# Two-layer sequence trunk: an attention layer, then a gated linear recurrence layer

A Trainium2 kernel in Tile, and a series of changes to it. Each change is traced through the code, then its result is given.

The kernel normalises 1152 tokens of width 1024, runs an attention layer with gated outputs, and then a layer with a short convolution, tanh gates and a first-order recurrence in both directions. Each token projection is built from three FP32R products of high and low halves, which TensorE accumulates in PSUM and ScalarE or VectorE evacuate. In the second layer the dictionary `ev` assigns convolution, gates, square root, scan and final product to positions between and after the 48 projection units. Large tiles share 20 `slab` slots and small ones 72 `mini` slots. Data dependencies on tiles order the engines, and `act` adds edges so that each table load stands between the activations of the old set and those of the new one.

## The inputs

The reference program's inputs, by name, type and shape:

~~~text
x_prompt: float32 [1, 128, 1024]
x_sample: float32 [1, 1024, 1024]
state_hgrn: float32 [1, 1, 2, 4, 128, 128]
cache_na_k: float32 [1, 1, 8, 128, 64]
cache_na_v: float32 [1, 1, 8, 128, 64]
state_rglru: float32 [1, 1, 2, 1024]
c: float32 [1, 1024]
c_ctx: float32 [1024]
norm_gain: float32 [2, 1024]
w_mod: float32 [2, 1024, 3072]
b_mod: float32 [2, 3072]
w_in_even: float32 [1, 1024, 4608]
w_out_even: float32 [1, 1024, 1024]
hgrn_lb_logits: float32 [2, 2, 512]
hgrn_out_gain: float32 [1, 4, 128]
na_rel_bias: float32 [1, 8, 15, 31]
w_in_odd: float32 [1, 1024, 2048]
w_out_odd: float32 [1, 1024, 1024]
conv_w: float32 [1, 4, 1024]
conv_b: float32 [1, 1024]
rg_gate_w: float32 [1, 2, 2, 8, 128, 128]
rg_gate_b: float32 [1, 2, 2, 1024]
rg_lambda: float32 [1, 2, 1024]
final_gain: float32 [1024]
~~~

## The kernel

This version passes the check below. Parts that the changes do not touch are left out, as marked.

~~~python
from contextlib import ExitStack
import concourse.bass as bass
import concourse.tile as tile
from concourse import mybir
from concourse._compat import with_exitstack
F32 = mybir.dt.float32
F32R = mybir.dt.float32r
BF = mybir.dt.bfloat16
I32 = mybir.dt.int32
AF = mybir.ActivationFunctionType
OP = mybir.AluOpType
AX = mybir.AxisListType
D = 1024
T = 1152
NCH = 3
CW = 384
EPS = 1e-6
SLAB = 1160
SM = {}
_o = 0
for _n, _w in (("cond", 16), ("ng", 16), ("logit", 16), ("ogain", 4), ("convw", 32), ("convb", 8),
               ("gateb", 32), ("lam", 16), ("s0", 16)):
    SM[_n] = (_o, _o + _w)
    _o += _w
NSM = _o
@with_exitstack
def trunk_kernel(ctx: ExitStack, tc: tile.TileContext, x, wm0, wm, bmr, wfe, wv, woe, wfo, woo, rgw, sm, st0,
                 kct, vcd, bias, msk, amask, cst, fg, y_out, ost, ok, ov, orl):
    nc = tc.nc
    const = ctx.enter_context(tc.tile_pool(name="const", bufs=1))
    mp = ctx.enter_context(tc.tile_pool(name="minis", bufs=72))
    sp = ctx.enter_context(tc.tile_pool(name="slabs", bufs=20))
    pp = ctx.enter_context(tc.tile_pool(name="psum", bufs=1, space=bass.MemoryType.PSUM))
    dp = ctx.enter_context(tc.tile_pool(name="scratch", bufs=1, space=bass.MemoryType.DRAM))
    V, A, G, PE = nc.vector, nc.scalar, nc.gpsimd, nc.tensor
    def mini(name, dt=F32):
        return mp.tile([128, CW], dt, name=name, tag="mini")
    def slab(name, shape=(128, T), dt=F32):
        return sp.tile(list(shape), dt, name=name, tag="slab")
    PB = {"mm": 3, "a": 2, "b": 2, "o": 1}
    def psum(tag, shape=(128, 512)):
        return pp.tile(list(shape), F32, name="ps_" + tag, tag=tag, bufs=PB[tag])
    def load(out, in_):
        return nc.sync.dma_start(out=out, in_=in_)
    def store(out, in_):
        return nc.sync.dma_start(out=out, in_=in_)
    chain = {"load": None, "set": None, "users": []}
    SETS = {AF.Sigmoid: (2,), AF.Exp: (6, 0), AF.Ln: (6,), AF.Tanh: (0,), AF.Sqrt: (3,)}
    def after(i, names):
        for n in names:
            tc.add_manual_dep(i, n, mybir.DependencyInfo(
                mybir.DependencyClass.NoSync, mybir.DependencyReason.DATA), reason="table order")
    def act(out, in_, func, **kw):
        if func in SETS and chain["set"] not in SETS[func]:
            ld = mybir.InstLoadActFuncSet(name=nc.get_next_instruction_name(), engine=nc.scalar.engine,
                                          act_func_set_id=SETS[func][0], ins=[], outs=[])
            nc.scalar.add_instruction(ld)
            after(ld, chain["users"])
            chain.update(load=ld.name, set=SETS[func][0], users=[])
        i = A.activation(out, in_, func, **kw)
        if func in SETS:
            after(i.ins, [chain["load"]])
            chain["users"].append(i.ins.name)
        return i
    smt = const.tile([128, NSM], F32, name="smt")
    load(smt, sm)
    cs = const.tile([128, 128], F32, name="cs")
    load(cs, cst)
    ident = cs
    am = const.tile([128, 256], I32, name="am")
    scm = const.tile([128, CW], BF, name="scm")
    epst = const.tile([128, 1], F32, name="epst")
    nhalf = const.tile([128, 1], F32, name="nhalf")
    vbc = const.tile([128, 512], F32, name="vbc")
    condS = const.tile([128, 8, 32], F32, name="condS")
    modA = [const.tile([128, 8, 2], F32, name=f"modA{l}") for l in range(2)]
    modB = [const.tile([128, 8, 2], F32, name=f"modB{l}") for l in range(2)]
    lbt = const.tile([128, 8], F32, name="lbt")
    oml = const.tile([128, 8], F32, name="oml")
    rgc = const.tile([128, 16], F32, name="rgc")
    nrgc = const.tile([128, 16], F32, name="nrgc")
    hgb = const.tile([128, 32], F32, name="hgb")
    rgfin = const.tile([128, 16], F32, name="rgfin")
    gate_d = dp.tile([2, 2, 1024], F32, name="gate_d")
    x1_d = dp.tile([9, 128, 1024], F32, name="x1_d")
    vb_d = dp.tile([8, 128, 512], F32, name="vb_d")
    def smc(n, i=None, j=None):
        a, b = SM[n]
        if i is None:
            return smt[:, a:b]
        return smt[:, a + i:a + (i + 1 if j is None else j)]
    V.memset(epst, EPS)
    V.memset(nhalf, -0.5)
# ... lines 94 to 96 left out
    csig = const.tile([128, 16], F32, name="csig")
    act(csig, smc("cond"), AF.Sigmoid)
    V.tensor_tensor(condS[:, :, 0:2], csig.rearrange("p (k c) -> p k c", c=2),
                    smc("cond").rearrange("p (k c) -> p k c", c=2), OP.mult)
    lg = smc("logit").rearrange("p (d w h) -> p d w h", d=2, w=2)
    t8 = [const.tile([128, 2, 4], F32, name=f"t8{i}") for i in range(3)]
    V.tensor_tensor(t8[0], lg[:, :, 0], lg[:, :, 1], OP.max)
    V.tensor_tensor(t8[1], lg[:, :, 0], t8[0], OP.subtract)
    V.tensor_tensor(t8[2], lg[:, :, 1], t8[0], OP.subtract)
    act(t8[1], t8[1], AF.Exp)
    act(t8[2], t8[2], AF.Exp)
    V.tensor_tensor(t8[0], t8[1], t8[2], OP.add)
    V.reciprocal(t8[0], t8[0])
    V.tensor_tensor(lbt.rearrange("p (d h) -> p d h", d=2), t8[1], t8[0], OP.mult)
    V.tensor_scalar(oml, lbt, -1.0, 1.0, OP.mult, OP.add)
    sp_t = [const.tile([128, 16], F32, name=f"sp{i}") for i in range(4)]
    lam = smc("lam")
    V.tensor_scalar(sp_t[0], lam, -1.0, None, OP.mult)
    V.tensor_tensor(sp_t[1], lam, sp_t[0], OP.max)
    act(sp_t[1], sp_t[1], AF.Exp, scale=-1.0)
    V.tensor_scalar(sp_t[2], sp_t[1], 2.0, None, OP.add)
    V.reciprocal(sp_t[2], sp_t[2])
    V.tensor_tensor(sp_t[1], sp_t[1], sp_t[2], OP.mult)
    V.tensor_tensor(sp_t[2], sp_t[1], sp_t[1], OP.mult)
    V.memset(sp_t[3], 1.0 / 17)
    for n in (15, 13, 11, 9, 7, 5, 3, 1):
        V.tensor_tensor(sp_t[3], sp_t[3], sp_t[2], OP.mult)
        V.tensor_scalar(sp_t[3], sp_t[3], 1.0 / n, None, OP.add)
    V.tensor_tensor(sp_t[3], sp_t[3], sp_t[1], OP.mult)
    V.tensor_scalar(sp_t[3], sp_t[3], 2.0, None, OP.mult)
    V.tensor_scalar(sp_t[0], sp_t[0], 0.0, None, OP.max)
    V.tensor_tensor(sp_t[3], sp_t[3], sp_t[0], OP.add)
    V.tensor_scalar(rgc, sp_t[3], 4.0, None, OP.mult)
    V.tensor_scalar(nrgc, sp_t[3], -4.0, None, OP.mult)
    V.tensor_scalar(hgb, smc("gateb"), 0.5, None, OP.mult)
    ORD1 = [0, 1, 2, 3]
    for j in range(4):
        ORD1 += [8 + j, 4 + j]
    ORD1 += [12, 13, 14, 15]
    wsrc = [wfe[i] for i in range(4)] + [wv[0, 0, 0], wv[0, 0, 1]] + [wfe[i] for i in range(4, 8)] \
        + [wv[0, 1, 0], wv[0, 1, 1]] \
        + [wfe[i] for i in range(8, 16)] + [wv[1, b, kh] for b in range(2) for kh in range(2)] \
        + [wfe[i] for i in range(16, 28)] + [woe[k] for k in range(8)] + [wfo[i] for i in ORD1] \
        + [woo[k] for k in range(8)]
    IVA = (4, 10)
    IH = (0, 6, 12, 16)
    IVB, IP, IWE, IFO, IWO = 20, 24, 36, 44, 60
    raw, split = {}, {}
    wstate = {"l": 0, "s": 0}
    def w_load(upto):
        while wstate["l"] <= min(upto, len(wsrc) - 1):
            i = wstate["l"]
            raw[i] = slab("wraw", (128, 1024))
            s = wsrc[i]
            load(raw[i], s.rearrange("p k n -> p (k n)") if len(s.shape) == 3 else s)
            wstate["l"] += 1
    def do_split(r, name, lo_eng=None):
        n = r.shape[1]
        hi, lo = slab(name + "h", (128, n), F32R), slab(name + "l", (128, n), F32R)
        act(hi, r, AF.Copy)
        (lo_eng or G).tensor_tensor(lo, r, hi.bitcast(F32), OP.subtract)
        return hi, lo
    def w_split(upto, lo_eng=None):
        w_load(upto)
        while wstate["s"] <= min(upto, len(wsrc) - 1):
            i = wstate["s"]
            split[i] = do_split(raw.pop(i), "w", lo_eng)
            wstate["s"] += 1
    def w_get(i, la_load, la_split):
        w_split(i)
        w_split(i + la_split)
        w_load(i + la_load)
        return split[i]
    rows = {}
    def mod_load(g, ks):
        for k in ks:
            for hf in range(2):
                t = slab("wm", (128, 1024))
                load(t, wm[g - 1, k, :, hf * 1024:(hf + 1) * 1024])
                rows[g, k, hf] = t
    def mod_row(g):
        t = slab("bmrow", (128, 512))
        ap = bass.AP(tensor=bmr.tensor, offset=bmr.offset + g * 2048, ap=[[512, 4], [0, 32], [1, 512]])
        load(t, ap)
        return t
    def mod_mm(g, ps, ks):
        for k in ks:
            for b in range(4):
                PE.matmul(ps[32 * b:32 * b + 32, :], condS[:, k, :],
                          rows[g, k, b // 2][:, (b % 2) * 512:(b % 2 + 1) * 512],
                          start=(k == 0), stop=(k == 7), skip_group_check=True)
    def mod_evac(g, ps, bm):
        R = slab("modR", (128, 512))
        V.tensor_tensor(R, ps, bm, OP.add)
        return R
    def mod_feat(R, tag):
        pt = psum(tag)
        for j in range(4):
            PE.transpose(pt[:, j * 128:(j + 1) * 128], R[:, j * 128:(j + 1) * 128], ident)
        return pt.rearrange("p (j g c) -> p g j c", j=4, c=32)
    def set_B(l, ptv, g0):
        V.tensor_copy(modB[l].rearrange("p (g j) c -> p g j c", g=2), ptv[:, g0:g0 + 2, :, 0:2])
    def set_A(l, ptv, g0):
        gn = smc("ng", 8 * l, 8 * l + 8).rearrange("p (g j) -> p g j", g=2)
        for g in range(2):
            V.scalar_tensor_tensor(modA[l].rearrange("p (g j) c -> p g j c", g=2)[:, g], ptv[:, g0 + g, :, 0:2],
                                   1.0, gn[:, g][:, :, None].to_broadcast([128, 4, 2]), op0=OP.add, op1=OP.mult)
    def gate_rows(l, R, g0):
        for b in range(2):
            store(gate_d[l, :, b * 512:(b + 1) * 512], R[32 * (g0 + b):32 * (g0 + b) + 2, :])
    hT = {}
    def stats(xt, junk, cuts=(0, D)):
        ss = const.tile([128, 6], F32, name="ss", bufs=4)
        for i, (p, q) in enumerate(zip(cuts, cuts[1:])):
            act(junk[:, p:q], xt[:, p:q], AF.Square, scale=1.0 / 32, accum_out=ss[:, i:i + 1])
            if i == 0:
                V.tensor_scalar(ss[:, 4:5], ss[:, 0:1], EPS, None, OP.add)
            else:
                V.tensor_tensor(ss[:, 4:5], ss[:, 4:5], ss[:, i:i + 1], OP.add)
        G.tensor_tensor(ss[:, 5:6], ss[:, 4:5], nhalf, OP.pow)
        return ss[:, 5:6]
    def norm_tile(xt, junk=None, cuts=(0, D)):
        rs = stats(xt, slab("junk", (128, 1024)) if junk is None else junk, cuts)
        out = []
        for a in (0, 384, 768):
            n = min(384, D - a)
            t = mini("xn")[:, 0:n]
            V.tensor_scalar(t, xt[:, a:a + n], rs, None, OP.mult)
            out.append(t)
        return out
    def to_hT(l, c, k, xn, tag, lo_eng=None):
        pt = psum(tag)
        for i in range(3):
            PE.transpose(pt[:, i * 128:(i + 1) * 128], xn[i][k // 3][:, (k % 3) * 128:(k % 3 + 1) * 128], ident)
        tmp = mini("htmp")
        segs = [(0, 128, 0), (128, CW, 1)] if c == 0 else [(0, CW, 1)]
        for a, b, cd in segs:
            V.tensor_scalar(tmp[:, a:b], pt[:, a:b], modA[l][:, k, cd:cd + 1], modB[l][:, k, cd:cd + 1],
                            OP.mult, OP.add)
        hi, lo = mini("hTh", F32R), mini("hTl", F32R)
        act(hi, tmp, AF.Copy)
        (lo_eng or G).tensor_tensor(lo, tmp, hi.bitcast(F32), OP.subtract)
        hT[k, c] = (hi, lo)
    def to_hT2(l, c, ks, xn, tag):
        pts = {}
        for k in ks:
            pts[k] = psum(tag)
            for i in range(3):
                PE.transpose(pts[k][:, i * 128:(i + 1) * 128], xn[i][k // 3][:, (k % 3) * 128:(k % 3 + 1) * 128],
                             ident)
        tmp = {k: mini("htmp") for k in ks}
        segs = [(0, 128, 0), (128, CW, 1)] if c == 0 else [(0, CW, 1)]
        for k in ks:
            for a, b, cd in segs:
                V.tensor_scalar(tmp[k][:, a:b], pts[k][:, a:b], modA[l][:, k, cd:cd + 1], modB[l][:, k, cd:cd + 1],
                                OP.mult, OP.add)
        for k in ks:
            hT[k, c] = (mini("hTh", F32R), mini("hTl", F32R))
            act(hT[k, c][0], tmp[k], AF.Copy)
        for k in ks:
            V.tensor_tensor(hT[k, c][1], tmp[k], hT[k, c][0].bitcast(F32), OP.subtract)
    ucount = [0]
    def mm_f(o, i, c, k):
        wh, wl = split[i]
        hh, hl = hT[k, c]
        w1, w2 = wh[:, k * 128:(k + 1) * 128], wl[:, k * 128:(k + 1) * 128]
        PE.matmul(o, w1, hh, start=(k == 0), stop=False)
        PE.matmul(o, w1, hl, start=False, stop=False)
        PE.matmul(o, w2, hh, start=False, stop=(k == 7))
    def unit_f(i, c, tag=None):
        ucount[0] += 1
        ps = psum(tag or ("o" if i >= IFO and ucount[0] % 4 == 0 else "mm"))
        o = ps[:, :CW]
        for k in range(8):
            mm_f(o, i, c, k)
        return o
    def unit_v(i, t):
        ps = psum("mm")
        o = ps[:, :256]
        c, tt = divmod(t, 3)
        for k in range(8):
            hh, hl = hT[k, c]
            hh, hl = hh[:, tt * 128:(tt + 1) * 128], hl[:, tt * 128:(tt + 1) * 128]
            wh, wl = split[i + k // 4]
            w1, w2 = wh[:, (k % 4) * 256:(k % 4 + 1) * 256], wl[:, (k % 4) * 256:(k % 4 + 1) * 256]
            PE.matmul(o, hh, w1, start=(k == 0), stop=False)
            PE.matmul(o, hh, w2, start=False, stop=False)
            PE.matmul(o, hl, w1, start=False, stop=(k == 7))
        return o
    agenda = {}
    clock = {"u": 0}
    def at(u, f, *a):
        agenda.setdefault(u, []).append((f, a))
    def tick():
        u = clock["u"]
        for f, a in agenda.pop(u, []):
            f(*a)
        clock["u"] = u + 1
    va = {}
    yT = {}
    HQ, HS, HK = {}, {}, {}
    def gate_evac(key, o, twice=False):
        t = mini("yT")
        if twice:
            act(t, o, AF.Tanh, scale=0.5)
            V.scalar_tensor_tensor(t, t, 1.0, o, op0=OP.add, op1=OP.mult)
        else:
            act(t, o, AF.Sigmoid)
            V.tensor_tensor(t, o, t, OP.mult)
        yT[key] = t
    def head_evac(h, n, c, o):
        if n == 0:
            HQ[h, c] = mini("q")
            act(HQ[h, c], o, AF.Copy)
        elif n < 3:
            if (h, n - 1) not in HS:
                HS[h, n - 1] = slab("s")
            act(HS[h, n - 1][:, c * CW:(c + 1) * CW], o, AF.Sigmoid)
            HK[h, n - 1, c] = mini("kp")
            act(HK[h, n - 1, c], o, AF.Sigmoid, scale=-1.0)
        else:
            gate_evac((h, c), o)
    bm0 = mod_row(0)
    xs = {}
    def x_load(ts):
        for t in ts:
            xs[t] = slab("xt", (128, 1024))
            load(xs[t], x[t])
    def mod0_load(jj):
        for kk in range(4):
            rows[jj, kk] = slab("wm", (128, 1024))
            load(rows[jj, kk], wm0[jj, :, kk * 1024:(kk + 1) * 1024])
# ... lines 329 to 337 left out
    for jj in range(4):
# ... lines 339 to 348 left out
        R = mini("modR0")[:, 0:128]
# ... lines 350 to 408 left out
    HC, HA, HT, HP, HAT, HEX, HO = {}, {}, {}, {}, {}, {}, {}
    def ew1(h, d):
# ... lines 411 to 418 left out
        anc = const.tile([128, 18], F32, name="anc", bufs=2)
        ex = const.tile([128, 28], F32, name="ex", bufs=4)
# ... lines 421 to 435 left out
    def ew1x(h, d):
        s, ex = HA[h, d], HEX[h, d]
        C = slab("eb")
        act(C, s, AF.Exp)
        act(s, s, AF.Exp, scale=-1.0)
        act(ex[:, 0:19], ex[:, 0:19], AF.Exp)
        HC[h, d] = C
# ... lines 443 to 463 left out
    def qt(h, d, c, r, n=128):
        if d == 0:
            return HC[h, 0][:, c * CW + r * n:c * CW + (r + 1) * n]
        return HQ[h, c][:, r * n:(r + 1) * n]
# ... lines 468 to 496 left out
    def ew3(h, d):
        a, ex, f = HA[h, d], HEX[h, d], d
        a3 = a.rearrange("p (t s) -> p t s", s=128)
        G.tensor_tensor(a3, a3, ex[:, 1 - f:18:2, None].to_broadcast([128, 9, 128]), OP.mult)
        for c in range(3):
            qv = HC[h, 0][:, c * CW:(c + 1) * CW] if d == 0 else HQ[h, c]
            q4 = qv.rearrange("p (t e s) -> p t e s", e=2, s=64)[:, :, 1 - f, :]
            V.tensor_tensor(q4, q4, ex[:, 6 * c + f:6 * c + 6:2, None].to_broadcast([128, 3, 64]), OP.mult)
    def ktrans(h, d):
        a = HA.pop((h, d))
        kt = slab("kt", (128, 9, 128))
        for t0, n in ((0, 4), (4, 4), (8, 1)):
            pb = psum("b")
            for t in range(n):
                PE.transpose(pb[:, t * 128:(t + 1) * 128], a[:, (t0 + t) * 128:(t0 + t + 1) * 128], ident)
            act(kt[:, t0:t0 + n, :].rearrange("p t d -> p (t d)"), pb[:, :n * 128], AF.Copy)
        HT[h, d] = kt
    def kv(h, d, gi):
        seq = [0] + (list(range(1, 8)) if d == 0 else list(range(8, 1, -1)))
        if gi == 0:
# ... lines 517 to 535 left out
    def o_chunk(h, c):
# ... lines 537 to 545 left out
        ss = const.tile([128, 8], F32, name="oss", bufs=3)
# ... lines 547 to 554 left out
    def o_trans(h, c):
        on = HO.pop((h, c))
        pt = psum("a")
        for r in range(3):
            z = slice(r * 128, (r + 1) * 128)
            PE.transpose(pt[:, z], on[:, z], ident)
        V.scalar_tensor_tensor(yT[h, c], pt[:, :CW], smc("ogain", h), yT[h, c], op0=OP.mult, op1=OP.mult)
    def o_done(h, c):
        if c == 2:
            for d in range(2):
                HP.pop((h, d))
                HEX.pop((h, d))
            HC.pop((h, 0))
            HAT.pop((h, 0))
            va.pop(h)
            for cc in range(3):
                HQ.pop((h, cc))
    def s0_load(h):
        for d in range(2):
            S0[h, d] = mini("st0")[:, 0:128]
            load(S0[h, d], st0[:, d * 4 + h, :])
    STEP = [0, 1, 3, 4, 7, 9, 10, 11, 13, 15, 17, 20, 21, 21]
    def head(h, first=None):
        i0 = IH[h]
        U = clock["u"] + (15 if h == 0 else 12)
# ... lines 580 to 609 left out
    BS = (0, 8, 24, 32)
    def vb_unit(b, t):
        o = unit_v(IVB + 2 * b, t)
        if t == 0:
            dst = vbc[:, b * 256:(b + 1) * 256]
        else:
            if (t - 1) // 2 not in vbt:
                vbt[(t - 1) // 2] = slab("vbt", (128, 2, 512))
            dst = vbt[(t - 1) // 2][:, (t - 1) % 2, b * 256:(b + 1) * 256]
        with tc.high_priority(200):
            act(dst, o, AF.Copy)
        tick()
    def band_copy(Rg):
        src = vbt.pop(Rg)
        store(vb_d[2 * Rg:2 * Rg + 2].rearrange("t p f -> p t f"), src)
        v0 = vb_d[2 * Rg]
        for jp in range(2):
            t = slab("vband", (128, 2, 512))
            vband[Rg, jp] = t
            for jj in range(2):
                load(t[:, jj, :], bass.AP(tensor=v0.tensor, offset=v0.offset + BS[2 * jp + jj] * 512,
                                          ap=[[64 * 512, 4], [512, 32], [1, 512]]))
# ... lines 632 to 643 left out
    def mod_step(g, k):
# ... lines 645 to 653 left out
        if k == 7:
            R = mod_evac(g, mst["ps"], mod_row(g))
# ... lines 656 to 662 left out
    def rows_of(c):
        out, o0, end = [], 128 if c == 0 else 0, CW
        while o0 < end:
            r = (c * CW + o0 - 128) // 64
            n = min(8 - r % 8, (end - o0) // 64)
            out.append((o0, r, n))
            o0 += n * 64
        return out
    def q_evac(dst, o, c):
        if c == 0:
            act(dst[:, 0:128], o[:, 0:128], AF.Copy, scale=-0.125)
        qv = dst[:, 128:T].rearrange("p (h j r c) -> p h r j c", h=2, j=4, r=8)
        for o0, r, n in rows_of(c):
            act(qv[:, r // 8, 8 - r % 8 - n:8 - r % 8][:, ::-1], o[:, o0:o0 + n * 64].rearrange("p (r j c) -> p r j c", r=n, j=4),
                         AF.Copy, scale=-0.125)
    kc_t, vc_t, mkt = [], [], []
    nbm = {}
    def cache_load():
        for p in range(4):
            t = mini("kc")[:, 0:128]
            load(t, kct[:, p, :])
            kc_t.append(t)
        for b in range(2):
            t = mini("vc")[:, 0:256]
            load(t, vcd[:, b * 256:(b + 1) * 256])
            vc_t.append(t)
    def mask_load():
        for v in range(6):
            t = mini("mkt")
            load(t, msk[v])
            mkt.append(t)
    def bias_load(p):
        for hf in range(2):
            for j in range(3):
                for h in (2 * p, 2 * p + 1):
                    t = mini("bT")
                    s0 = 4 if hf == 0 else 0
                    ap = bass.AP(tensor=bias.tensor, offset=bias.offset + h * 35328 + j * 736 + s0 * 32,
                                 ap=[[32, 8], [2208, 16], [1, 384]])
                    load(t, ap)
                    n = mini("nbm")
                    (V if p == 0 and h else G).tensor_tensor(n, mkt[hf * 3 + j], t, OP.subtract)
                    nbm[h, hf, j] = n
# ... lines 706 to 709 left out
    JT = (0, 1, 1, 2)
    aR, aP, aPT, aO = {}, {}, {}, {}
    def grid(apx, e):
        return apx[64 * e:64 * e + 64, 128:T].rearrange("p (r c) -> p r c", c=64)
    def a_score(i):
        p, hf, j = items[i]
        P = slab("P", (128, 2, 512))
        nm = const.tile([128, 8], F32, name="nm", bufs=3)
        if hf >= 0:
            S = [psum("mm"), psum("o" if i % 2 else "mm")]
# ... lines 720 to 736 left out
        else:
            S = [psum("mm"), psum("o" if i % 2 else "mm")]
# ... lines 739 to 741 left out
            for e in range(2):
                s_ = S[e][:, 0:128]
                V.tensor_reduce(nm[:, 4 * e + 1:4 * e + 2], s_, AX.X, OP.min)
                act(P[:, e, 0:128], s_, AF.Exp, scale=-1.0, bias=nm[:, 4 * e + 1:4 * e + 2],
                             accum_out=nm[:, 4 * e + 2:4 * e + 3])
                V.reciprocal(nm[:, 4 * e + 3:4 * e + 4], nm[:, 4 * e + 2:4 * e + 3])
# ... lines 748 to 751 left out
    def a_trans(i):
        p, hf, j = items[i]
        P = aP.pop(i)
        PT = slab("PT", (128, 2, 512))
        n = 4 if hf >= 0 else 1
        for e in range(2):
            pt = psum("a")
            for a in range(n):
                PE.transpose(pt[:, a * 128:(a + 1) * 128], P[:, e, a * 128:(a + 1) * 128], ident)
            act(PT[:, e, :n * 128], pt[:, :n * 128], AF.Copy)
        aPT[i] = PT
    def a_pv(i):
        p, hf, j = items[i]
        PT = aPT.pop(i)
        if hf >= 0:
            if j == 0:
                aO[p, hf] = psum("b")
            o = aO[p, hf][:, j * 128:(j + 1) * 128]
            for a in range(4):
                for e in range(2):
                    cc = slice((2 * p + e) * 64, (2 * p + e) * 64 + 64)
                    lv = vband[a + hf, j // 2][:, j % 2, cc] if a < 3 else vc_t[p // 2][:, ((2 * p + e) % 4) * 64:((2 * p + e) % 4) * 64 + 64]
                    PE.matmul(o[64 * e:64 * e + 64, :], lv, PT[:, e, a * 128:(a + 1) * 128], start=(a == 0),
                              stop=(a == 3), skip_group_check=True)
            if j == 3:
                ov4 = aO.pop((p, hf)).rearrange("p (j r c) -> p j r c", j=4, r=8)
                for c in range(3):
                    for o0, r, n in rows_of(c):
                        if r // 8 == hf:
                            yv = yT[4 + p, c][:, o0:o0 + n * 64].rearrange("p (r j c) -> p j r c", r=n, j=4)
                            V.tensor_tensor(yv, ov4[:, :, 8 - r % 8 - n:8 - r % 8, :][:, :, ::-1], yv, OP.mult)
        else:
            o = psum("b")
            for e in range(2):
                cc = slice((2 * p + e) * 64, (2 * p + e) * 64 + 64)
                PE.matmul(o[64 * e:64 * e + 64, 0:128], vbc[:, cc], PT[:, e, 0:128], start=True, stop=True,
                          skip_group_check=True)
            V.tensor_tensor(yT[4 + p, 0][:, 0:128], o[:, 0:128], yT[4 + p, 0][:, 0:128], OP.mult)
    U = clock["u"]
    at(U + 2, mod_load, 1, [0])
# ... lines 792 to 794 left out
    for p in range(4):
        for n in range(3):
            i = IP + 3 * p + n
            w_get(i, 0, 1 if i + 1 < IWE else 0)
            if n < 2:
                dst = slab("kq")
                (ak, aq)[n][p] = dst
            for c in range(3):
                o = unit_f(i, c, (None, "a", "b")[c] if p == 3 and n == 2 else None)
                tick()
                z = slice(c * CW, (c + 1) * CW)
                if n == 0:
                    act(dst[:, z], o, AF.Copy)
                elif n == 1:
                    q_evac(dst, o, c)
                else:
                    gate_evac((4 + p, c), o, True)
                    if p == 3:
                        for k in range(8):
# ... lines 814 to 818 left out
            if n == 0:
                store(ok[p], dst[:, 0:128])
            split.pop(i)
    while agenda:
# ... lines 823 to 839 left out
    def y_split(c, ks=range(8)):
        for k in ks:
            yv = yT.pop((k, c))
            hi, lo = mini("yh", F32R), mini("yl", F32R)
            act(hi, yv, AF.Copy)
            V.tensor_tensor(lo, yv, hi.bitcast(F32), OP.subtract)
            ysp[k, c] = (hi, lo)
    YS0, YS1, HT1 = (1, 3), (0, 3), (3, 7)
    HALVES = (0, 512, 1024)
    def out_tiles(i0, ts, last=8, cuts=HALVES):
        ps = {t: [psum("o" if n == 1 and p else "mm") for p in cuts[:-1]] for n, t in enumerate(ts)}
        for ks in (range(last), range(last, 8)):
            for t in ts:
                c, tt = divmod(t, 3)
                z = slice(tt * 128, (tt + 1) * 128)
                for o, p, q in zip(ps[t], cuts, cuts[1:]):
                    for k in ks:
                        yh, yl = ysp[k, c]
                        wh, wl = split[i0 + k]
                        PE.matmul(o[:, :q - p], yh[:, z], wh[:, p:q], start=(k == 0), stop=False)
                        PE.matmul(o[:, :q - p], yh[:, z], wl[:, p:q], start=False, stop=False)
                        PE.matmul(o[:, :q - p], yl[:, z], wh[:, p:q], start=False, stop=(k == 7))
        return ps
    def resid(ps, gt, xt, cuts=HALVES):
        r = slab("res", (128, 1024))
        for o, p, q in zip(ps, cuts, cuts[1:]):
            V.tensor_tensor(r[:, p:q], o[:, :q - p], gt[:, p:q], OP.mult)
            V.tensor_tensor(xt[:, p:q], xt[:, p:q], r[:, p:q], OP.add)
        return r
    def gate_tile(l, cd):
        t = slab("gate", (128, 1024))
        src = gate_d[l, cd]
        load(t, bass.AP(tensor=src.tensor, offset=src.offset, ap=[[0, 128], [1, 1024]]))
        return t
# ... lines 874 to 877 left out
    for t in range(9):
        xt = slab("xt", (128, 1024))
        load(xt, x[t])
        ps = out_tiles(IWE, [t])[t]
        r = resid(ps, gt, xt)
        if t == 0:
            gt = gate_tile(0, 1)
        store(x1_d[t], xt)
        xn[t] = norm_tile(xt, r, HALVES)
        if t in YS0:
            y_split(1 + YS0.index(t))
        if t in HT1:
            c = HT1.index(t)
            for k in range(8):
                to_hT(1, c, k, [xn[3 * c + i] for i in range(3)], "b")
    for i in range(8):
        split.pop(IWE + i)
    gt = None
    gw = {}
    def gw_get(h):
        r = slab("gwr", (128, 512))
        load(r, rgw[h].rearrange("p g n -> p (g n)"))
        t = slab("gw", (128, 2, 512), F32R)
        hi, lo = t[:, 0], t[:, 1]
        act(hi, r, AF.Copy)
        G.tensor_tensor(lo, r, hi.bitcast(F32), OP.subtract)
        gw[h] = (hi, lo)
    XP, XC, XS, GR, GI, RH = {}, {}, {}, {}, {}, {}
    def xc_of(j, a, b):
        o = 0 if b <= 128 else 3
        return XC[j][:, a + o:b + o]
    def conv(j):
        xp = XP.pop(j)
        acc = slab("xc", (128, 1155))
        w = [smc("convw", 4 * j + i) for i in range(4)]
        V.tensor_scalar(acc, xp[:, 0:1155], w[0], smc("convb", j), OP.mult, OP.add)
        for i in (1, 2, 3):
            V.scalar_tensor_tensor(acc, xp[:, i:i + 1155], w[i], acc, op0=OP.mult, op1=OP.add)
        hi, lo = slab("xch", dt=F32R), slab("xcl", dt=F32R)
        XC[j], XS[j] = acc, (hi, lo)
        for a, b in ((0, 128), (128, T)):
            act(hi[:, a:b], xc_of(j, a, b), AF.Copy)
        for a, b in ((0, 128), (128, T)):
            V.tensor_tensor(lo[:, a:b], xc_of(j, a, b), hi[:, a:b].bitcast(F32), OP.subtract)
    def gates(j, d):
        hi, lo = XS[j]
        wh, wl = gw[j]
        GR[j, d] = slab("gr")
        dst = [mini("yT") for c in range(3)] if d == 0 or j < 6 else None
        if d == 0:
            for c in range(3):
                yT[j, c] = dst[c]
        else:
            if dst is None:
                gi = slab("gi")
                dst = [gi[:, c * CW:(c + 1) * CW] for c in range(3)]
            GI[j] = dst
        for c in range(3):
            z = slice(c * CW, (c + 1) * CW)
            for q in range(2):
                g = 2 * d + q
                ps = psum(("a", "b")[q])
                o = ps[:, :CW]
                n = slice(g * 128, (g + 1) * 128)
                PE.matmul(o, wh[:, n], hi[:, z], start=True, stop=False)
                PE.matmul(o, wh[:, n], lo[:, z], start=False, stop=False)
                PE.matmul(o, wl[:, n], hi[:, z], start=False, stop=True)
                i = (d * 2 + q) * 8 + j
                act(GR[j, d][:, z] if q == 0 else dst[c], o, AF.Tanh, scale=0.5, bias=hgb[:, i:i + 1])
        if d == 1:
            XS.pop(j)
            gw.pop(j)
    RT = {}
    def rg_exp(j, d):
        r = GR[j, d]
        t = RT[j, d] = slab("rt")
        ci = slice(d * 8 + j, d * 8 + j + 1)
        act(t, r, AF.Tanh, scale=rgc[:, ci], bias=rgc[:, ci])
        act(r, r, AF.Exp, scale=nrgc[:, ci], bias=nrgc[:, ci])
        t2 = slab("ra")
        if d:
            act(t2, r, AF.Square)
        else:
            G.tensor_tensor(t2, r, r, OP.mult)
        V.scalar_tensor_tensor(t, t2, 1.0, t, op0=OP.add, op1=OP.mult)
    def rg_sqrt(j, d):
        act(RT[j, d], RT[j, d], AF.Sqrt, scale=0.25)
    def rg_scan(j, d):
        a, r = GR.pop((j, d)), RT.pop((j, d))
        ci = d * 8 + j
        s0c = smc("s0", ci)
        us = [yT[j, c] for c in range(3)] if d == 0 else GI.pop(j)
        segs = ((0, 0, 128), (0, 128, CW), (1, CW, 2 * CW), (2, 2 * CW, T))
        for c, x0, x1 in segs:
            u = us[c][:, x0 - c * CW:x1 - c * CW]
            V.scalar_tensor_tensor(u, u, 1.0, xc_of(j, x0, x1), op0=OP.add, op1=OP.mult)
        for c in range(3):
            G.tensor_tensor(us[c], us[c], r[:, c * CW:(c + 1) * CW], OP.mult)
        prev = {0: 0.0, 128: s0c} if d == 0 else {128: 0.0, T: s0c}
        for c, x0, x1 in segs[::-1] if d else segs:
            u, av = us[c][:, x0 - c * CW:x1 - c * CW], a[:, x0:x1]
            st = prev.get(x1 if d else x0)
            if st is None:
                st = us[c + 1][:, 0:1] if d else us[c - 1][:, CW - 1:CW]
            if d:
                u, av = u[:, ::-1], av[:, ::-1]
            V.tensor_tensor_scan(u, av, u, st, OP.mult, OP.add)
        V.tensor_copy(rgfin[:, ci:ci + 1], us[0][:, 0:1] if d else us[0][:, 127:128])
        if d:
            XC.pop(j)
            for c in range(3):
                V.tensor_tensor(yT[j, c], yT[j, c], us[c], OP.add)
    POS1 = {n: IFO + i for i, n in enumerate(ORD1)}
    def xb_unit(j, c):
        if j not in XP:
            XP[j] = slab("xp", (128, SLAB))
            V.memset(XP[j][:, 0:2], 0.0)
            V.memset(XP[j][:, 130:133], 0.0)
            V.memset(XP[j][:, 1157:1158], 0.0)
        w_get(POS1[j], 3, 3)
        o = unit_f(POS1[j], c)
        if c == 0:
            act(XP[j][:, 2:130], o[:, 0:128], AF.Copy)
            act(XP[j][:, 133:389], o[:, 128:CW], AF.Copy)
        else:
            act(XP[j][:, 5 + c * CW:5 + (c + 1) * CW], o, AF.Copy)
        if c == 2:
            split.pop(POS1[j])
    SG = {}
    def g_unit(j, c):
        w_get(POS1[8 + j], 3, 3)
        if j not in SG:
            SG[j] = slab("sg")
        o = unit_f(POS1[8 + j], c)
        sg = SG[j][:, c * CW:(c + 1) * CW]
        act(sg, o, AF.Tanh, scale=0.5)
        V.scalar_tensor_tensor(sg, sg, 1.0, o, op0=OP.add, op1=OP.mult)
        if c == 2:
            split.pop(POS1[8 + j])
    def y_fin(j):
        for c in range(3):
            V.scalar_tensor_tensor(yT[j, c], yT[j, c], 0.5, SG[j][:, c * CW:(c + 1) * CW], op0=OP.mult, op1=OP.mult)
        SG.pop(j)
    def rg_front(j):
        gates(j, 0)
        gates(j, 1)
        for d in range(2):
            rg_exp(j, d)
    def rg_root(j):
        for d in range(2):
            rg_sqrt(j, d)
    def rg_back(j):
        for d in range(2):
            rg_scan(j, d)
    def conv_all(j):
        gw_get(j)
        conv(j)
    PF = [8, 12, 17, 24, 27, 32, 38, 44]
    PC = [3, 4, 3, 14, 19, 26, 26, 37]
    PK = [18, 16, 18, 32, 50, 37, 55, 56]
    PS = [11, 17, 22, 26, 32, 38, 42, 51]
    PY = [29, 25, 37, 38, 34, 42, 50, 57]
    WP = [45, 44, 51, 47]
    seq = [(n, c) for n in ORD1 for c in range(3)]
    ends = {n: i + 1 for i, (n, c) in enumerate(seq)}
    ev = {}
    for j in range(8):
        for p, f in ((max(ends[j], PC[j]), conv_all), (PF[j], rg_front), (PS[j], rg_root), (max(PK[j], PS[j]), rg_back),
                     (max(PK[j] + 1, PS[j] + 1, ends[8 + j], PY[j]), y_fin)):
            ev.setdefault(p, []).append((f, j))
    for j, c in ((0, 0), (0, 1), (1, 0), (1, 1)):
        xb_unit(j, c)
    for k in range(8):
        to_hT(1, 2, k, [xn[6 + i] for i in range(3)], "b")
    xn.clear()
    for pos in range(max(ev) + 1):
        for f, j in ev.pop(pos, []):
            f(j)
        if pos in WP:
            w_split(IWO + 3 + WP.index(pos), V)
        if pos >= 48:
            continue
        n, c = seq[pos]
        if n < 8:
            if n >= 2 or c == 2:
                xb_unit(n, c)
        else:
            g_unit(n - 8, c)
    store(orl, rgfin)
    hT.clear()
    w_split(IWO + 7, V)
    y_split(0, range(8))
    pst = out_tiles(IWO, (0, 1), 6)
    gt = gate_tile(1, 0)
    fgt = slab("fg", (128, 1024))
    load(fgt, bass.AP(tensor=fg.tensor, offset=fg.offset, ap=[[0, 128], [1, 1024]]))
    for t in range(9):
        xt = slab("xt", (128, 1024))
        load(xt, x1_d[t])
        cuts = HALVES if t < 8 else (0, 512, 768, 1024)
        ps = pst[t] if t < 2 else out_tiles(IWO, [t], 8, cuts)[t]
        r = resid(ps, gt, xt, cuts)
        if t == 0:
            gt = gate_tile(1, 1)
# ... lines 1082 to 1086 left out
        else:
# ... lines 1088 to 1090 left out
            V.tensor_scalar(f[:, 512:], f[:, 512:], rs, None, OP.mult)
            act(f[:, :512], f[:, :512], AF.Copy, scale=rs)
            for p, q in ((512, 1024), (0, 512)):
                store(y_out[t, :, p:q], f[:, p:q])
        if t in YS1:
            y_split(1 + YS1.index(t))
_OUTS = [((9, 128, 1024), "float32"), ((128, 8, 128), "float32"), ((4, 128, 128), "float32"),
         ((128, 512), "float32"), ((128, 16), "float32")]
def _lay_out(i):
    import numpy as np
    def fm(a):
        n = a.shape[-1] // 128
        a = a.reshape(a.shape[:-1] + (n, 128))
        return np.moveaxis(a, -1, 0)
# ... lines 1105 to 1115 left out
    def blocks(w, n):
        return w.reshape(8, 128, n, 128).transpose(2, 1, 0, 3)
# ... lines 1118 to 1130 left out
    sm = {
# ... lines 1132 to 1135 left out
        "convw": fm(i["conv_w"][0]).transpose(0, 2, 1).reshape(128, 32),
        "convb": fm(i["conv_b"][0]),
        "gateb": fm(i["rg_gate_b"][0]).reshape(128, 32),
        "lam": fm(i["rg_lambda"][0]).reshape(128, 16),
# ... lines 1140 to 1146 left out
    S = np.zeros((8, 16, 3, 23, 32), np.float32)
    for c in range(16):
        for j, off in enumerate((15, 7, -1)):
            lo, hi = max(0, c - off), min(32, c - off + 31)
            S[:, c, j, 4:19, lo:hi] = rb[:, :, lo - c + off:hi - c + off]
    o["bias"] = S
    r, c = np.arange(7, -1, -1)[:, None, None, None], np.arange(16)[None, :, None, None]
    kr, kc = np.arange(12)[None, None, :, None], np.arange(32)[None, None, None, :]
# ... lines 1155 to 1167 left out
_INS = ["x", "wm0", "wm", "bmr", "wfe", "wv", "woe", "wfo", "woo", "rgw", "sm", "st0", "kct", "vcd", "bias", "msk", "amask",
        "cst", "fg"]
def kernel(**inputs):
    import numpy as np
    import concourse.bacc as _bacc
    import concourse.tile as _tile
    from concourse import mybir as _mybir
    from concourse.bass_utils import run_bass_kernel_spmd as _run
    laid = _lay_out({k: np.asarray(v) for k, v in inputs.items()})
    nc = _bacc.Bacc("TRN2", target_bir_lowering=False, num_devices=1)
    arrays, args = {}, []
    for n in _INS:
        a = np.ascontiguousarray(laid[n])
        arrays[f"in_{n}_dram"] = a
        args.append(nc.dram_tensor(f"in_{n}_dram", a.shape, _mybir.dt.from_np(a.dtype), kind="ExternalInput").ap())
    for k, (shape, dtype) in enumerate(_OUTS):
        args.append(nc.dram_tensor(f"out_{k}_dram", shape, _mybir.dt.from_np(np.dtype(dtype)),
# ... lines 1185 to 1195 left out
~~~

## The check

Each version is built for the chip and then run in the instruction-level simulator with its race detector on. The run must end, and the outputs must be finite and agree with the reference within bounds. A version can fail by a data race (a PSUM bank conflict among them), a semaphore race, a deadlock, NaN or inf, wrong values, a read of memory that it has not written, or a refusal by the build. The simulator fills memory that was never written with NaN and refuses most reads of bytes that still belong to an earlier tile. Tile gives a tile its slot at its first write; tiles of one tag take their slots in the order in which the code first writes them, while other ready work may be reordered; a deadlock over slots is found when the kernel is built.

## Change 1, to the kernel above

~~~diff
--- before.py
+++ after.py
@@ -1,4 +1,5 @@
 from contextlib import ExitStack
+from functools import partial
 import concourse.bass as bass
 import concourse.tile as tile
 from concourse import mybir
@@ -126,7 +127,7 @@
     V.tensor_scalar(sp_t[3], sp_t[3], 2.0, None, OP.mult)
     V.tensor_scalar(sp_t[0], sp_t[0], 0.0, None, OP.max)
     V.tensor_tensor(sp_t[3], sp_t[3], sp_t[0], OP.add)
-    V.tensor_scalar(rgc, sp_t[3], 4.0, None, OP.mult)
+    V.tensor_scalar(rgc, sp_t[3], 2.0, None, OP.mult)
     V.tensor_scalar(nrgc, sp_t[3], -4.0, None, OP.mult)
     V.tensor_scalar(hgb, smc("gateb"), 0.5, None, OP.mult)
     ORD1 = [0, 1, 2, 3]
@@ -910,7 +911,7 @@
         xp = XP.pop(j)
         acc = slab("xc", (128, 1155))
         w = [smc("convw", 4 * j + i) for i in range(4)]
-        V.tensor_scalar(acc, xp[:, 0:1155], w[0], smc("convb", j), OP.mult, OP.add)
+        act(acc, xp[:, 0:1155], AF.Identity, scale=w[0], bias=smc("convb", j))
         for i in (1, 2, 3):
             V.scalar_tensor_tensor(acc, xp[:, i:i + 1155], w[i], acc, op0=OP.mult, op1=OP.add)
         hi, lo = slab("xch", dt=F32R), slab("xcl", dt=F32R)
@@ -919,34 +920,42 @@
             act(hi[:, a:b], xc_of(j, a, b), AF.Copy)
         for a, b in ((0, 128), (128, T)):
             V.tensor_tensor(lo[:, a:b], xc_of(j, a, b), hi[:, a:b].bitcast(F32), OP.subtract)
-    def gates(j, d):
+    GD = {}
+    GROUPS = [(d, c, q) for d in range(2) for c in range(3) for q in range(2)]
+    def gates(j, part):
         hi, lo = XS[j]
         wh, wl = gw[j]
-        GR[j, d] = slab("gr")
-        dst = [mini("yT") for c in range(3)] if d == 0 or j < 6 else None
-        if d == 0:
-            for c in range(3):
-                yT[j, c] = dst[c]
-        else:
-            if dst is None:
-                gi = slab("gi")
-                dst = [gi[:, c * CW:(c + 1) * CW] for c in range(3)]
-            GI[j] = dst
-        for c in range(3):
+        for d, c, q in GROUPS[3 * part:3 * part + 3]:
+            if (j, d) not in GR:
+                GR[j, d] = slab("gr")
+                dst = [mini("yT") for _ in range(3)] if d == 0 or j < 6 else None
+                if d == 0:
+                    for cc in range(3):
+                        yT[j, cc] = dst[cc]
+                else:
+                    if dst is None:
+                        gi = slab("gi")
+                        dst = [gi[:, cc * CW:(cc + 1) * CW] for cc in range(3)]
+                    GI[j] = dst
+                GD[j, d] = dst
             z = slice(c * CW, (c + 1) * CW)
-            for q in range(2):
-                g = 2 * d + q
-                ps = psum(("a", "b")[q])
-                o = ps[:, :CW]
-                n = slice(g * 128, (g + 1) * 128)
-                PE.matmul(o, wh[:, n], hi[:, z], start=True, stop=False)
-                PE.matmul(o, wh[:, n], lo[:, z], start=False, stop=False)
-                PE.matmul(o, wl[:, n], hi[:, z], start=False, stop=True)
-                i = (d * 2 + q) * 8 + j
-                act(GR[j, d][:, z] if q == 0 else dst[c], o, AF.Tanh, scale=0.5, bias=hgb[:, i:i + 1])
-        if d == 1:
+            g = 2 * d + q
+            ps = psum(("a", "b")[q])
+            o = ps[:, :CW]
+            n = slice(g * 128, (g + 1) * 128)
+            PE.matmul(o, wh[:, n], hi[:, z], start=True, stop=False)
+            PE.matmul(o, wh[:, n], lo[:, z], start=False, stop=False)
+            PE.matmul(o, wl[:, n], hi[:, z], start=False, stop=True)
+            i = (d * 2 + q) * 8 + j
+            act(GR[j, d][:, z] if q == 0 else GD[j, d][c], o, AF.Tanh, scale=0.5, bias=hgb[:, i:i + 1])
+        if part == 1:
+            GD.pop((j, 0))
+            rg_exp(j, 0)
+        if part == 3:
+            GD.pop((j, 1))
             XS.pop(j)
             gw.pop(j)
+            rg_exp(j, 1)
     RT = {}
     def rg_exp(j, d):
         r = GR[j, d]
@@ -1018,11 +1027,6 @@
         for c in range(3):
             V.scalar_tensor_tensor(yT[j, c], yT[j, c], 0.5, SG[j][:, c * CW:(c + 1) * CW], op0=OP.mult, op1=OP.mult)
         SG.pop(j)
-    def rg_front(j):
-        gates(j, 0)
-        gates(j, 1)
-        for d in range(2):
-            rg_exp(j, d)
     def rg_root(j):
         for d in range(2):
             rg_sqrt(j, d)
@@ -1042,7 +1046,8 @@
     ends = {n: i + 1 for i, (n, c) in enumerate(seq)}
     ev = {}
     for j in range(8):
-        for p, f in ((max(ends[j], PC[j]), conv_all), (PF[j], rg_front), (PS[j], rg_root), (max(PK[j], PS[j]), rg_back),
+        for p, f in ((max(ends[j], PC[j]), conv_all), *[(min(PF[j] + n, PS[j]), partial(gates, part=n)) for n in range(4)],
+                     (PS[j], rg_root), (max(PK[j], PS[j]), rg_back),
                      (max(PK[j] + 1, PS[j] + 1, ends[8 + j], PY[j]), y_fin)):
             ev.setdefault(p, []).append((f, j))
     for j, c in ((0, 0), (0, 1), (1, 0), (1, 1)):
~~~

The change halves the `rgc` constant, moves the first convolution tap to an `AF.Identity` activation, and splits `gates` into four parts scheduled at successive positions, with `rg_exp` called from inside them. Two things are to be checked: whether all four parts of `gates` precede `rg_root` for each `j`, and whether the product formed in `rg_exp` from `rgc`, `nrgc` and `t2` still equals one minus the squared decay.

`PF` is [8, 12, 17, 24, 27, 32, 38, 44] and `PS` is [11, 17, 22, 26, 32, 38, 42, 51]. With the cap, part 3 stands at 11, 15, 20, 26, 30, 35, 41 and 47. Only `j` = 0 and 3 meet `rg_root` at its own position, and the tuple lists the parts ahead of `(PS[j], rg_root)`. All four parts precede the root.

Write s for `sp_t[3]`, r for the tanh in `GR`, and w = 4s(1+r). `nrgc` is -4s, so the `AF.Exp` leaves the decay a = exp(-w). `rgc` is now 2s, so the `AF.Tanh` gives tanh(w/2) = (1-a)/(1+a). `t2` is still a², and the last line of `rg_exp` forms (1+a²)(1-a)/(1+a). One minus a² needs tanh(w) in that product.

At a = 0.5 the product is 0.417 and one minus a² is 0.75. Since s > 0 and r > -1, a lies between 0 and 1, and the product is too small everywhere. `rg_scan` scales its inputs by half the root of it, so `rgfin`, stored to `orl`, and `yT`, which feeds `y_out`, hold wrong values.

Verdict: it gives wrong values.

Result: the version gave wrong values.

~~~text
output 0 (1, 128, 1024): relative error 6.586e-02 (under 2e-2 is asked for); farthest at (0, 58, 855): 23.205265045166016 for 31.781553268432617
output 1 (1, 1024, 1024): relative error 9.853e-02 (under 2e-2 is asked for); farthest at (0, 250, 766): -32.4788703918457 for -43.45619583129883
output 2 (1, 1, 2, 4, 128, 128): relative error 6.089e-06 (under 2e-2 is asked for); farthest at (0, 0, 1, 0, 84, 74): 6.551926612854004 for 6.552052021026611
output 3 (1, 1, 8, 128, 64): relative error 6.969e-07 (under 2e-2 is asked for); farthest at (0, 0, 0, 39, 9): 11.291825294494629 for 11.29184627532959
output 4 (1, 1, 8, 128, 64): relative error 6.898e-07 (under 2e-2 is asked for); farthest at (0, 0, 7, 48, 50): -11.761078834533691 for -11.761059761047363
[cut]
~~~

## Change 2, to the kernel above

This one passes the check and is taken as given; some later changes start from it.

~~~diff
--- before.py
+++ after.py
@@ -1,4 +1,5 @@
 from contextlib import ExitStack
+from functools import partial
 import concourse.bass as bass
 import concourse.tile as tile
 from concourse import mybir
@@ -126,7 +127,7 @@
     V.tensor_scalar(sp_t[3], sp_t[3], 2.0, None, OP.mult)
     V.tensor_scalar(sp_t[0], sp_t[0], 0.0, None, OP.max)
     V.tensor_tensor(sp_t[3], sp_t[3], sp_t[0], OP.add)
-    V.tensor_scalar(rgc, sp_t[3], 4.0, None, OP.mult)
+    V.tensor_scalar(rgc, sp_t[3], 2.0, None, OP.mult)
     V.tensor_scalar(nrgc, sp_t[3], -4.0, None, OP.mult)
     V.tensor_scalar(hgb, smc("gateb"), 0.5, None, OP.mult)
     ORD1 = [0, 1, 2, 3]
@@ -910,7 +911,7 @@
         xp = XP.pop(j)
         acc = slab("xc", (128, 1155))
         w = [smc("convw", 4 * j + i) for i in range(4)]
-        V.tensor_scalar(acc, xp[:, 0:1155], w[0], smc("convb", j), OP.mult, OP.add)
+        act(acc, xp[:, 0:1155], AF.Identity, scale=w[0], bias=smc("convb", j))
         for i in (1, 2, 3):
             V.scalar_tensor_tensor(acc, xp[:, i:i + 1155], w[i], acc, op0=OP.mult, op1=OP.add)
         hi, lo = slab("xch", dt=F32R), slab("xcl", dt=F32R)
@@ -919,34 +920,42 @@
             act(hi[:, a:b], xc_of(j, a, b), AF.Copy)
         for a, b in ((0, 128), (128, T)):
             V.tensor_tensor(lo[:, a:b], xc_of(j, a, b), hi[:, a:b].bitcast(F32), OP.subtract)
-    def gates(j, d):
+    GD = {}
+    GROUPS = [(d, c, q) for d in range(2) for c in range(3) for q in range(2)]
+    def gates(j, part):
         hi, lo = XS[j]
         wh, wl = gw[j]
-        GR[j, d] = slab("gr")
-        dst = [mini("yT") for c in range(3)] if d == 0 or j < 6 else None
-        if d == 0:
-            for c in range(3):
-                yT[j, c] = dst[c]
-        else:
-            if dst is None:
-                gi = slab("gi")
-                dst = [gi[:, c * CW:(c + 1) * CW] for c in range(3)]
-            GI[j] = dst
-        for c in range(3):
+        for d, c, q in GROUPS[3 * part:3 * part + 3]:
+            if (j, d) not in GR:
+                GR[j, d] = slab("gr")
+                dst = [mini("yT") for _ in range(3)] if d == 0 or j < 6 else None
+                if d == 0:
+                    for cc in range(3):
+                        yT[j, cc] = dst[cc]
+                else:
+                    if dst is None:
+                        gi = slab("gi")
+                        dst = [gi[:, cc * CW:(cc + 1) * CW] for cc in range(3)]
+                    GI[j] = dst
+                GD[j, d] = dst
             z = slice(c * CW, (c + 1) * CW)
-            for q in range(2):
-                g = 2 * d + q
-                ps = psum(("a", "b")[q])
-                o = ps[:, :CW]
-                n = slice(g * 128, (g + 1) * 128)
-                PE.matmul(o, wh[:, n], hi[:, z], start=True, stop=False)
-                PE.matmul(o, wh[:, n], lo[:, z], start=False, stop=False)
-                PE.matmul(o, wl[:, n], hi[:, z], start=False, stop=True)
-                i = (d * 2 + q) * 8 + j
-                act(GR[j, d][:, z] if q == 0 else dst[c], o, AF.Tanh, scale=0.5, bias=hgb[:, i:i + 1])
-        if d == 1:
+            g = 2 * d + q
+            ps = psum(("a", "b")[q])
+            o = ps[:, :CW]
+            n = slice(g * 128, (g + 1) * 128)
+            PE.matmul(o, wh[:, n], hi[:, z], start=True, stop=False)
+            PE.matmul(o, wh[:, n], lo[:, z], start=False, stop=False)
+            PE.matmul(o, wl[:, n], hi[:, z], start=False, stop=True)
+            i = (d * 2 + q) * 8 + j
+            act(GR[j, d][:, z] if q == 0 else GD[j, d][c], o, AF.Tanh, scale=0.5, bias=hgb[:, i:i + 1])
+        if part == 1:
+            GD.pop((j, 0))
+            rg_exp(j, 0)
+        if part == 3:
+            GD.pop((j, 1))
             XS.pop(j)
             gw.pop(j)
+            rg_exp(j, 1)
     RT = {}
     def rg_exp(j, d):
         r = GR[j, d]
@@ -954,14 +963,9 @@
         ci = slice(d * 8 + j, d * 8 + j + 1)
         act(t, r, AF.Tanh, scale=rgc[:, ci], bias=rgc[:, ci])
         act(r, r, AF.Exp, scale=nrgc[:, ci], bias=nrgc[:, ci])
-        t2 = slab("ra")
-        if d:
-            act(t2, r, AF.Square)
-        else:
-            G.tensor_tensor(t2, r, r, OP.mult)
-        V.scalar_tensor_tensor(t, t2, 1.0, t, op0=OP.add, op1=OP.mult)
     def rg_sqrt(j, d):
         act(RT[j, d], RT[j, d], AF.Sqrt, scale=0.25)
+        V.scalar_tensor_tensor(RT[j, d], GR[j, d], 1.0, RT[j, d], op0=OP.add, op1=OP.mult)
     def rg_scan(j, d):
         a, r = GR.pop((j, d)), RT.pop((j, d))
         ci = d * 8 + j
@@ -1018,11 +1022,6 @@
         for c in range(3):
             V.scalar_tensor_tensor(yT[j, c], yT[j, c], 0.5, SG[j][:, c * CW:(c + 1) * CW], op0=OP.mult, op1=OP.mult)
         SG.pop(j)
-    def rg_front(j):
-        gates(j, 0)
-        gates(j, 1)
-        for d in range(2):
-            rg_exp(j, d)
     def rg_root(j):
         for d in range(2):
             rg_sqrt(j, d)
@@ -1042,7 +1041,8 @@
     ends = {n: i + 1 for i, (n, c) in enumerate(seq)}
     ev = {}
     for j in range(8):
-        for p, f in ((max(ends[j], PC[j]), conv_all), (PF[j], rg_front), (PS[j], rg_root), (max(PK[j], PS[j]), rg_back),
+        for p, f in ((max(ends[j], PC[j]), conv_all), *[(min(PF[j] + n, PS[j]), partial(gates, part=n)) for n in range(4)],
+                     (PS[j], rg_root), (max(PK[j], PS[j]), rg_back),
                      (max(PK[j] + 1, PS[j] + 1, ends[8 + j], PY[j]), y_fin)):
             ev.setdefault(p, []).append((f, j))
     for j, c in ((0, 0), (0, 1), (1, 0), (1, 1)):
~~~

## Change 3, on top of change 2

~~~diff
--- before.py
+++ after.py
@@ -1022,6 +1022,11 @@
         for c in range(3):
             V.scalar_tensor_tensor(yT[j, c], yT[j, c], 0.5, SG[j][:, c * CW:(c + 1) * CW], op0=OP.mult, op1=OP.mult)
         SG.pop(j)
+    def rg_front(j):
+        gates(j, 0)
+        gates(j, 1)
+        for d in range(2):
+            rg_exp(j, d)
     def rg_root(j):
         for d in range(2):
             rg_sqrt(j, d)
@@ -1041,7 +1046,7 @@
     ends = {n: i + 1 for i, (n, c) in enumerate(seq)}
     ev = {}
     for j in range(8):
-        for p, f in ((max(ends[j], PC[j]), conv_all), *[(min(PF[j] + n, PS[j]), partial(gates, part=n)) for n in range(4)],
+        for p, f in ((max(ends[j], PC[j]), conv_all), *[(PF[j] - 1 + n, partial(gates, part=n)) for n in range(4)],
                      (PS[j], rg_root), (max(PK[j], PS[j]), rg_back),
                      (max(PK[j] + 1, PS[j] + 1, ends[8 + j], PY[j]), y_fin)):
             ev.setdefault(p, []).append((f, j))
~~~

The change starts the four parts of `gates` one position earlier, drops the cap at `PS[j]`, and adds back an `rg_front` that nothing in `ev` calls. Two things are to be checked: whether part 0 follows `conv_all` and part 3 precedes `rg_root` for every `j`, and whether the `slab` and `mini` slots that the parts first write are freed without waiting on later work.

`conv_all` stands at 3, 6, 9, 14, 19, 26, 30, 37 and part 0 at 7, 11, 16, 23, 26, 31, 37, 43. Part 3 stands at 10, 14, 19, 26, 29, 34, 40, 46, and `PS` equals it only at 26, where the parts are appended first. Both orders hold.

Part 0 of `j` = 2, 5, 6 now precedes the previous `rg_root`, whose table load waits for its `AF.Tanh` through `chain["users"]`. At 37 the minis are 48 `hT`, 18 `yT`, and three each for `GI[4]` and `GI[5]`: all 72. `rg_back(4)` is coded at 50, but it opens no tile and needs only the root of 32, so it returns three.

Ahead of part 0, and without the slabs that an `rg_back` or `y_fin` already able to run returns, the unreleased slabs are 22 at 16 and at 31, and 19 at 37. At 31 they are 8 split halves, 5 of `j` = 4, 8 of `j` = 5 and 6, and `SG[3]`. Matmuls through 32 need only PSUM, where "mm" and "o" hold four outputs, and they free one split pair; `SG[3]` then gets its slot and takes their outputs, so that the matmuls through 35 can run and free a second pair. Those through 20 free two split pairs for 16. The 20 slots suffice without a circle.

Verdict: it passes the check.

Result: the version passed the check.

## Change 4, to the kernel above

~~~diff
--- before.py
+++ after.py
@@ -984,7 +984,6 @@
             V.tensor_tensor_scan(u, av, u, st, OP.mult, OP.add)
         V.tensor_copy(rgfin[:, ci:ci + 1], us[0][:, 0:1] if d else us[0][:, 127:128])
         if d:
-            XC.pop(j)
             for c in range(3):
                 V.tensor_tensor(yT[j, c], yT[j, c], us[c], OP.add)
     POS1 = {n: IFO + i for i, n in enumerate(ORD1)}
@@ -994,7 +993,7 @@
             V.memset(XP[j][:, 0:2], 0.0)
             V.memset(XP[j][:, 130:133], 0.0)
             V.memset(XP[j][:, 1157:1158], 0.0)
-        w_get(POS1[j], 3, 3)
+        w_get(POS1[j], 3, 1)
         o = unit_f(POS1[j], c)
         if c == 0:
             act(XP[j][:, 2:130], o[:, 0:128], AF.Copy)
~~~

The change stops popping `XC[j]` at the end of `rg_scan` and shortens the split lookahead of `w_get` in `xb_unit` from three to one. Two things are to be checked: whether the `xc` slabs give back their slots while `XC` still holds them, and whether each `split` entry is written before its unit reads it, in an order that the `slab` slots allow.

`conv` puts `acc` into `XC[j]` once per `j`, and only `xc_of`, called from `conv` and `rg_scan`, reads it. The last such read is in `rg_scan(j, 1)`. A slot's release is generated from the instructions that access the tile, and `XC.pop(j)` emits no instruction. Without it the set of accessors is the same, so each `xc` slab gives back its slot after that scan.

`w_get` calls `w_split(i)` before `unit_f` reads `split[i]`, whatever the lookahead, and these units call `split.pop` only at `c == 2`. With `w_get(POS1[j], 3, 1)` weights i+2 and i+3 may wait as one raw slab each, where a split pair takes two. The next `g_unit` still asks for three ahead. Unit `IFO + 6`, for example, starts with pairs 6 and 7 and raws 8 and 9, six slabs. Splitting 8 raises that to eight and then seven, and splitting 9 to nine and then eight.

The kernel's old lookahead reaches the same nine there with three pairs, one raw and two new halves. Elsewhere the weights hold no more slabs than before, and other slabs keep their order, so no write lacks a slot for this.

Verdict: it passes the check.

Result: the version passed the check.

## Change 5, on top of change 2

~~~diff
--- before.py
+++ after.py
@@ -911,7 +911,7 @@
         xp = XP.pop(j)
         acc = slab("xc", (128, 1155))
         w = [smc("convw", 4 * j + i) for i in range(4)]
-        act(acc, xp[:, 0:1155], AF.Identity, scale=w[0], bias=smc("convb", j))
+        V.tensor_scalar(acc, xp[:, 0:1155], w[0], smc("convb", j), OP.mult, OP.add)
         for i in (1, 2, 3):
             V.scalar_tensor_tensor(acc, xp[:, i:i + 1155], w[i], acc, op0=OP.mult, op1=OP.add)
         hi, lo = slab("xch", dt=F32R), slab("xcl", dt=F32R)
~~~

The change moves the first tap of `conv` from a ScalarE `AF.Identity` activation to a VectorE `tensor_scalar` with the same weight and bias. Two things are to be checked: whether `tensor_scalar` gives `acc` the scaled and biased value that the three later taps build on, and whether every column of `xp[:, 0:1155]` is written before that read.

`w[0]` is `smc("convw", 4 * j)` and the bias is `smc("convb", j)`, both one column of `smt`, which is F32 on 128 partitions. The Trainium skill, in "VectorE: DVE Perf Modes", allows a [P, 1] scalar per partition and asks that two of them share a dtype, which these do. With `OP.mult, OP.add` the line writes `xp` times `w[0]` plus the bias to all 1155 columns of `acc`. The taps i = 1, 2, 3 each read `acc` and add `xp[:, i:i + 1155]` times `w[i]`, so the bias enters once, and the dependency on the tile orders the four writes.

`xb_unit` clears columns 0:2, 130:133 and 1157:1158. Unit `c == 0` fills 2:130 and 133:389, `c` = 1 fills 389:773, and `c` = 2 fills 773:1157. That covers 0 to 1157 without a gap. The first tap reads 0 to 1154 and the fourth reads 3 to 1157. `conv_all` stands at `max(ends[j], PC[j])`, and `ends[j]` is one past the position of unit (j, 2), so all three units are coded ahead of the read.

Verdict: it passes the check.

Result: the version passed the check.
